# A change to a kernel

A Trainium2 kernel in raw Bass. Each change is traced through the code before it is run; then its result is given, and at the end why.

## The inputs

From the reference program:

~~~python
D_MODEL = 1024
BATCH = 1
SEQ = 512
DEPTH = 1
CHUNK = 64
N_META = 16
N_PAD = CHUNK - N_META
EPS = 1e-6
SSD_EXPAND = 2
SSD_D_INNER = SSD_EXPAND * D_MODEL
SSD_HEAD_DIM = 64
SSD_N_HEADS = SSD_D_INNER // SSD_HEAD_DIM
SSD_N_GROUPS = 8
SSD_HEADS_PER_GROUP = SSD_N_HEADS // SSD_N_GROUPS
SSD_D_STATE = 128
SSD_CONV_W = 4
SSD_CONV_DIM = SSD_D_INNER + 2 * SSD_N_GROUPS * SSD_D_STATE
SC_WIDTH = D_MODEL
SC_CONV_W = 3
N_BRANCH = 2
PEER_HEADS = 8
PEER_N_KEYS = 128
PEER_N_EXPERTS = PEER_N_KEYS * PEER_N_KEYS
PEER_D_KEY = 256
PEER_HALF = PEER_D_KEY // 2
PEER_TOPK = 16
PEER_BLOCK = CHUNK
PROJ_SIZES = (
    SSD_D_INNER,
    SSD_D_INNER,
    SSD_N_GROUPS * SSD_D_STATE,
    SSD_N_GROUPS * SSD_D_STATE,
    SSD_N_HEADS,
    SC_WIDTH,
    SC_WIDTH,
    SC_WIDTH,
    N_BRANCH * D_MODEL,
)
PROJ_TOTAL = sum(PROJ_SIZES)
MIX_WIDTH = D_MODEL
ATTN_WIDTH = MIX_WIDTH // 2
N_HEADS = 8
HEAD_DIM = ATTN_WIDTH // N_HEADS
POOL_WIDTH = MIX_WIDTH - ATTN_WIDTH
def setup_inputs(seed=0):
    out = dict(first_inputs(seed))
    for name, value in second_inputs(seed + 1).items():
        if name != "x":
            out[name + "_2"] = value
    return out
def setup_inputs(seed=0):
    import zlib
    import numpy as np
    out = dict(_drawn_inputs(seed))
    spreads = {}
    factors = {'ssd_conv_b': 3.663, 'ssd_d': 12.163, 'ssd_norm': 3.027, 'ln_ffn': 3.686}
    for name, (base, spread) in spreads.items():
        noise = np.random.default_rng([zlib.crc32(name.encode()), seed]).standard_normal(out[name].shape)
        drawn = base * np.exp(spread * noise) if base else spread * noise
        out[name] = __import__('jax').numpy.asarray(drawn.astype(out[name].dtype))
    for name, factor in factors.items():
        out[name] = (out[name] * factor).astype(out[name].dtype)
    return out
~~~

## The kernel

This version passes the check below. Parts that the changes do not touch are left out, as marked.

~~~python
from contextlib import ExitStack
import numpy as np
import concourse.bass as bass
from concourse import mybir
F32 = mybir.dt.float32
U32 = mybir.dt.uint32
ALU = mybir.AluOpType
ACT = mybir.ActivationFunctionType
AX = mybir.AxisListType
MUL, ADD, SUB = ALU.mult, ALU.add, ALU.subtract
T = 512
NT = 4
META = 16
L = META + T
WSLOT = 3072
G = 8
NEG = -3.0e38
class Queue:
    def __init__(self, sem, chain):
        self.sem, self.chain, self.n, self.items, self.seen = sem, chain, 0, [], {}
        self.cost = 0.0
        self.stream, self.tail, self.base = "main", {}, None
    def waits(self, after):
        need = {}
        def walk(x):
            if x is None:
                return
            if isinstance(x, tuple) and len(x) == 2 and isinstance(x[1], int):
                s, v = x
                if need.get(id(s), (s, 0))[1] < v:
                    need[id(s)] = (s, v)
            else:
                for y in x:
                    walk(y)
        walk(after)
        for k, (s, v) in need.items():
            if self.seen.get(k, 0) < v:
                self.seen[k] = v
                self.items.append(("wait", s, v))
    def __call__(self, fn, *after, mark=True):
        if self.chain:
            back = self.tail.get(self.stream, 0) if self.base is None else self.base
            if back:
                after = after + ((self.sem, back),)
        self.waits(after)
        if mark:
            self.n += 1
            self.tail[self.stream] = self.n
            self.items.append(("op", fn, self.sem, 1))
            return (self.sem, self.n)
        self.items.append(("op", fn, None, 0))
        return None
    def last(self):
        return (self.sem, self.tail.get(self.stream, 0) if self.chain else self.n)
    def apart(self, to=None):
        self.base = self.tail.get(self.stream, 0) if to is None else to
    def together(self):
        self.base = None
    def emit(self, eng):
        for it in self.items:
            if it[0] == "wait":
                eng.wait_ge(it[1], it[2])
            else:
                ins = it[1](eng)
                if it[2] is not None:
                    ins.then_inc(it[2], it[3])
class Lane:
    def __init__(self, sem):
        self.sem, self.n = sem, 0
    def start(self, queue, fn, *after):
        queue.waits((after, (self.sem, self.n) if self.n else None))
        self.n += 16
        queue.items.append(("op", fn, self.sem, 16))
        return (self.sem, self.n)
def b3(ap, n):
    return ap.unsqueeze(2).to_broadcast([ap.shape[0], ap.shape[1], n])
def bmid(ap, n):
    return ap.unsqueeze(1).to_broadcast([ap.shape[0], n, ap.shape[1]])
VEC = {}
# ... lines 80 to 84 left out
NVEC = _o
CON = {"ident": (0, 128), "ut": (128, 256), "sl": (256, 384), "neg": (384, 512), "ones": (512, 640),
       "iota": (640, 656), "rc": (656, 720)}
NCON = 720
NW = 3
NR = 8
ASPLIT = ((0, 2), (2, 4))
BSPLIT = ((0, 2), (2, 3), (3, 4))
EW = 1.3
VW = 1.5
SX = 1.6
def build(nc, A, out):
    ctx = ExitStack()
    with ctx:
        sem = lambda n: ctx.enter_context(nc.semaphore(n))
        sbx = lambda cx, n, s, d=F32: cx.enter_context(nc.sbuf_tensor(n, s, d))
        sb = lambda n, s, d=F32: sbx(ctx, n, s, d)
        V, S, P, Gp, D = (Queue(sem("s_dve"), True), Queue(sem("s_act"), True), Queue(sem("s_pe"), False),
                          Queue(sem("s_pool"), True), Queue(sem("s_sp"), False))
# ... lines 104 to 106 left out
        C = {k: con[:, a:b] for k, (a, b) in CON.items()}
        W = {k: vec[:, a:b] for k, (a, b) in VEC.items()}
# ... lines 109 to 119 left out
        junk = sb("junk", [128, 1024])
        eidx = sb("eidx", [128, NT, 128], U32)
        gate = sb("gate", [128, NT, 128])
        ring = [sb(f"ring{i}", [128, 1024]) for i in range(NR)]
        u2 = sb("u2", [128, 1024])
# ... lines 125 to 132 left out
        bank = [ctx.enter_context(nc.psum_tensor(f"ps{i}", [128, 512], F32)) for i in range(8)]
        bfree = [None] * 8
        wlane, wfree, wn = [lane(f"wl{i}") for i in range(NW)], [None] * NW, [0]
        rl, rf = [lane(f"rl{i}") for i in range(NR)], [None] * NR
        turn = {"lo": 0, "hi": 0}
        def take(which="lo"):
            i = turn[which] % 4 + (4 if which == "hi" else 0)
            turn[which] += 1
            return i, bfree[i]
        def fence():
            return [q.last() for q in (V, S, P) if q.n]
        def weights(src, n, *after):
            i = wn[0] % NW
            wn[0] += 1
            tok = wlane[i].start(D, lambda e: e.dma_start(wr[i][:, 0:n], src), wfree[i], after)
            return i, wr[i], tok
        def size(ap):
            n = 1
            for x in ap.shape[1:]:
                n *= x
            return n
        def mm(o, l, r, start, stop, *after, mark=False):
            P.cost += max(64, size(r)) / 600.0
            return P(lambda e: e.matmul(o, l, r, start=start, stop=stop, skip_group_check=True), *after, mark=mark)
        def tr(o, i, idn, *after, mark=False):
            P.cost += 0.12
            return P(lambda e: e.transpose(o, i, idn), *after, mark=mark)
        def vts(o, i, a, b, o0, o1=None, *after):
            V.cost += 0.07 + size(i) / 1500.0
            return V(lambda e: e.tensor_scalar(o, i, a, b, o0, **({} if o1 is None else {"op1": o1})), *after)
        def vtt(o, a, b, op, *after):
            V.cost += 0.07 + size(a) / 960.0
            return V(lambda e: e.tensor_tensor(o, a, b, op), *after)
        def stt(o, a, s, b, op0, op1, *after):
            V.cost += 0.07 + size(a) / 960.0
            return V(lambda e: e.scalar_tensor_tensor(out=o, in0=a, scalar=s, in1=b, op0=op0, op1=op1), *after)
        def act(o, i, f, *after, **kw):
            return S(lambda e: e.activation(o, i, f, **kw), *after)
        def copy(o, i, *after):
            V.cost += 0.07 + size(i) / 960.0
            return V(lambda e: e.tensor_copy(o, i), *after)
        def mset(o, v, *after):
            return V(lambda e: e.memset(o, v), *after)
        def recip(o, i, *after):
            return V(lambda e: e.reciprocal(o, i), *after)
        def red(o, i, op, *after):
            V.cost += 0.07 + size(i) / 960.0
            return V(lambda e: e.tensor_reduce(o, i, AX.X, op), *after)
        def top8(v8, i8, x, drop, *after):
            V.cost += (3 if drop else 2) * (0.1 + size(x) / 960.0)
            V(lambda e: e.max(v8, x), *after)
            r = V(lambda e: e.max_index(i8, v8, x))
            if drop:
                r = V(lambda e: e.match_replace(out=x, in_to_replace=v8, in_values=x, imm_value=NEG))
            return r
        def load(name, o, src, *after):
            return lane(name).start(D, lambda e: e.dma_start(o, src), *after)
        def store(ln, o, src, *after):
            return ln.start(S, lambda e: e.dma_start(o, src), *after)
        def rsqrt(o, ss, tmp, inv_n, *after):
            v, a = tmp
            t = vts(v, ss, inv_n, 1e-6, MUL, ADD, *after)
            t = act(a, v, ACT.Ln, t)
            t = act(a, a, ACT.Exp, scale=-0.5)
            vtt(o, a, a, MUL, t)
            vtt(o, o, v, MUL)
            vts(o, o, -0.5, 1.5, MUL, ADD)
            return vtt(o, o, a, MUL)
        def softplus(o, x, tmp, *after):
            e, w, l = tmp
            vts(l, x, -1.0, None, MUL, None, *after)
            t = vtt(l, l, x, ALU.min)
            t = act(e, l, ACT.Exp, t)
            t = vts(w, e, 1.0, None, ADD, None, t)
            t = act(l, w, ACT.Ln, t)
            vts(w, w, -1.0, None, ADD, None, t)
            vts(o, w, 0.0, None, ALU.is_equal)
            vtt(l, l, o, ADD)
            vtt(w, w, o, ADD)
            recip(w, w)
            vtt(l, l, w, MUL)
            vtt(l, l, e, MUL)
            vts(o, x, 0.0, None, ALU.max)
            return vtt(o, o, l, ADD)
        def merge(*streams):
            live = [[0.0, s, x] for s, x in streams if s is not None]
            while live:
                one = min(live, key=lambda x: x[0])
                p, v = P.cost, V.cost
                if next(one[1], None) is None:
                    live.remove(one)
                    continue
                one[0] += max(P.cost - p, V.cost - v) + one[2]
                yield True
        t_con = load("l_con", con[:], A["con"])
        t_vec = load("l_vec", vec[:], A["vec"])
        t_x = [load(f"l_x{t}", h2[:, t, :], A["x"][128 * t:128 * t + 128, :]) for t in range(2)]
        t_wdt = load("l_wdt", wdt[:], A["wdt"])
        got = {}
        def mixer(t0, t1):
# ... lines 233 to 236 left out
            chunks = ([(0, 16, None)] if m0 else []) + [(m0 + 128 * c, 128, c) for c in range(nt)]
            nc_ = len(chunks)
            f = fence()
            with ExitStack() as pa:
# ... lines 241 to 272 left out
                mset(sm[:], 1.0, f)
                for q, (src, w_, col, tk) in enumerate(srcs):
                    tt = act(junk[0:w_, :], src, ACT.Square, f, tk, V.last(), P.last() if P.n else None,
                             accum_out=sm[0:w_, q:q + 1])
                rsqrt(sm[:, 8:12], sm[:, 0:4], (sm[:, 16:20], sm[:, 24:28]), 1.0 / 1024, tt)
                for q, (src, w_, col, tk) in enumerate(srcs):
                    tk = vts(junk[0:w_, :], src, sm[0:w_, 8 + q:9 + q], None, MUL, None, P.last() if P.n else None)
                    for kk in (0, 4):
                        i, fr = take()
                        for k in range(kk, kk + 4):
                            m = tr(bank[i][:, (k - kk) * 128:(k - kk) * 128 + w_], junk[0:w_, k * 128:(k + 1) * 128],
                                   ident[0:w_, 0:w_], fr, tk, t_con, mark=(k == kk + 3))
                        S.apart()
                        for k in range(kk, kk + 4):
# ... lines 287 to 291 left out
                if m0:
                    ta = act(aneg[:], W["alog"], ACT.Exp, t_vec)
                    vts(aneg[:], aneg[:], -1.0, None, MUL, None, ta)
                mset(dt[:], 0.0)
                i, fr = take()
                for c, (col, w_, _) in enumerate(chunks):
                    for k in range(8):
                        m = mm(bank[i][0:w_, 32 * c:32 * c + 32], uT[:, k, col:col + w_], wdt[:, 32 * k:32 * k + 32],
                               k == 0, k == 7, tu, fr, t_wdt, mark=(k == 7))
                for c, (col, w_, _) in enumerate(chunks):
                    td = vtt(dt[0:w_, c, :], bank[i][0:w_, 32 * c:32 * c + 32], W["dtb"][0:w_, :], ADD, m)
                bfree[i] = td
                dflat, aflat = dt[:].rearrange("p c h -> p (c h)"), av[:].rearrange("p c h -> p (c h)")
                softplus(aflat, dflat, [x[:] for x in sp])
                copy(dflat, aflat)
                ta = vtt(av[:], dt[:], bmid(aneg[:], nc_), MUL)
                i, fr = take()
                for c, (col, w_, _) in enumerate(chunks):
                    mm(bank[i][0:w_, 32 * c:32 * c + 32], ut[0:w_, 0:w_], av[0:w_, c, :], c == 0, True, ta, fr)
                for c, (col, w_, _) in enumerate(chunks):
                    m = mm(bank[i][:, 256 + 32 * c:288 + 32 * c], ones[0:w_, :], av[0:w_, c, :], False, True, mark=True)
                mset(te[:], 0.0)
                for c, (col, w_, _) in enumerate(chunks):
                    copy(ac[0:w_, c, :], bank[i][0:w_, 32 * c:32 * c + 32], m)
                    t1 = vtt(te[0:w_, c, :], bank[i][0:w_, 256 + 32 * c:288 + 32 * c], ac[0:w_, c, :], SUB)
                for c, (col, w_, _) in enumerate(chunks):
                    act(ea[0:w_, c, :], ac[0:w_, c, :], ACT.Exp, t1)
                    act(te[0:w_, c, :], te[0:w_, c, :], ACT.Exp)
                    t_dec = act(et[:, c, :], bank[i][:, 256 + 32 * c:288 + 32 * c], ACT.Exp)
                bfree[i] = t_dec
                yield True
                f_y = fence()
                def conv_in(hst, width):
                    b = cnt[0] % 3
                    cnt[0] += 1
                    if m0:
                        tk = mset(xp[b][:, 0:width], 0.0, xpf[b])
                    else:
                        tk = copy(xp[b][:, 0:width], hst, xpf[b])
                    return b, xp[b], tk
                def short_units(j):
                    k_ = {}
                    def product(s_):
                        if s_ == 2:
                            k_["w"] = weights(A["wsc"][j], 3072)
                        wi, w, tw = k_["w"]
                        off = m0 if s_ == 0 else 0
                        i, fr = take()
                        for k in range(8):
                            m = mm(bank[i][:, 0:n - off], w[:, k * 384 + s_ * 128:k * 384 + s_ * 128 + 128],
                                   uT[:, k, off:n], k == 0, k == 7, fr, tw, tu, mark=(k == 7))
                        if s_ == 0:
                            wfree[wi] = m
                        k_[s_] = (i, m)
                    def keep_x():
                        i, m = k_[2]
                        bfree[i] = k_["x"] = act(xs_[:], bank[i][:, 0:n], ACT.Copy, m, got.get("xs_"), f)
                    def times():
                        i, m = k_[1]
                        b, x, _ = conv_in(hsc[:, j, :], 2)
                        bfree[i] = got["xs_"] = vtt(x[:, 2:2 + n], bank[i][:, 0:n], xs_[:], MUL, k_["x"], m)
                        copy(hsc[:, j, :], x[:, n:n + 2])
                        sw, cv = W["scw"], tmpy[:, 0:nr]
                        vts(cv, x[:, m0:m0 + nr], sw[:, 3 * j:3 * j + 1], None, MUL)
                        for k in (1, 2):
                            xpf[b] = stt(cv, x[:, m0 + k:m0 + k + nr], sw[:, 3 * j + k:3 * j + k + 1], cv, MUL, ADD)
                    def finish():
                        i, m = k_[0]
                        bfree[i] = vtt(scT[:, j, :], bank[i][:, 0:nr], tmpy[:, 0:nr], MUL, m)
# ... lines 361 to 367 left out
                    def product(s_):
                        if s_ in (0, 3):
                            k_["w"] = weights(A["wg"][g, s_ // 3], 3072)
                        wi, w, tw = k_["w"]
                        so = 128 * s_ if s_ < 3 else 0
                        i, fr = take()
                        for k in range(8):
                            m = mm(bank[i][:, 0:n], w[:, k * 384 + so:k * 384 + so + 128], uT[:, k, :], k == 0, k == 7,
                                   fr, tw, tu, mark=(k == 7))
                        if s_ == 2:
                            wfree[wi] = m
                        k_[s_] = (i, m)
# ... lines 380 to 394 left out
                    def smooth(s_):
                        k_["xc"] = act(xg[:, s_, :], xg[:, s_, :], ACT.Silu, k_[("v", s_)],
                                       bias=W["convb"][:, 4 * g + s_:4 * g + s_ + 1])
                    def z_product():
                        wi, w, tw = k_["w"]
                        i, fr = take()
                        for c in range(nt):
                            for k in range(8):
                                m = mm(bank[i][:, 256 * c:256 * c + 256], uT[:, k, m0 + 128 * c:m0 + 128 * c + 128],
                                       w[:, k * 384 + 128:k * 384 + 384], k == 0, k == 7, fr, tw, mark=(k == 7))
                        wfree[wi] = m
                        k_["z"] = (i, m)
                    def z_keep():
                        i, m = k_["z"]
                        bfree[i] = k_["tz"] = act(zs[g % 2][:].rearrange("p a b -> p (a b)"), bank[i][:, 0:256 * nt],
                                                  ACT.Silu, m, v_done[g % 2], f)
                        for j in range(2):
                            k_["td"] = act(dD[g % 2][:, j, :], ident, ACT.Copy, pe_done[g % 2], f,
                                           scale=W["dskip"][:, 2 * g + j:2 * g + j + 1])
                    def ready():
                        cur[g] = (k_["xc"], k_["tz"], k_["td"])
                    def unit(s_):
                        return (lambda: product(s_), lambda: convolve(s_), lambda: smooth(s_))
                    return [unit(s_) for s_ in range(4)] + [(z_product, z_keep, ready)]
                def pipeline(units):
                    for q in range(len(units) + 2):
                        for lag in range(3):
                            if 0 <= q - lag < len(units) and units[q - lag][lag] is not None:
                                units[q - lag][lag]()
                        yield True
                def scan(g):
                    xg, zg, dg = xc[g % 2], zs[g % 2], dD[g % 2]
                    t_xc, t_z, t_d = cur[g]
                    free = got.get("scan")
                    real = [(c, col, q) for c, (col, w_, q) in enumerate(chunks) if q is not None]
                    tms, ts_, tx, tb, txw = {}, {}, {}, {}, {}
                    def slopes(c, q):
                        S.apart()
                        for h in range(4):
                            ts_[q] = act(sla[q][:, h, :], sl, ACT.Copy, ta, free, f,
                                         scale=av[:, c, 4 * g + h:4 * g + h + 1])
                        S.together()
                    def turn_chunk(c, col, w_):
                        i, fr = take("hi")
                        for s_ in range(3):
                            m = tr(bank[i][0:w_, s_ * 128:s_ * 128 + 128], xg[:, s_, col:col + w_], ident, fr, t_xc,
                                   mark=(s_ == 2))
                        return i, m
                    def keep_chunk(c, w_, i, m):
                        S.apart()
                        tb[c] = act(btm[c][0:w_, :], bank[i][0:w_, 256:384], ACT.Copy, m, free, f)
                        for h in range(4):
                            bfree[i] = tx[c] = act(xdt[c][0:w_, 64 * h:64 * h + 64], bank[i][0:w_, 64 * h:64 * h + 64],
                                                   ACT.Copy, ta, scale=dt[0:w_, c, 4 * g + h:4 * g + h + 1])
                        S.together()
                        txw[c] = vtt(xw[c][0:w_, :].rearrange("p (h e) -> p h e", h=4),
                                     xdt[c][0:w_, :].rearrange("p (h e) -> p h e", h=4),
                                     b3(te[0:w_, c, 4 * g:4 * g + 4], 64), MUL, tx[c], t_dec)
                    for c, col, q in real:
                        slopes(c, q)
                    held = {}
                    for c, (col, w_, q) in enumerate(chunks):
                        held[c] = turn_chunk(c, col, w_)
                        yield True
                        if q is not None:
                            i, fr = take("hi")
                            for h in range(4):
# ... lines 462 to 465 left out
                        yield True
                        if q is not None:
                            i, m = held[("d", q)]
                            bfree[i] = tms[q] = act(mt[:, q].rearrange("p a b -> p (a b)"), bank[i][:], ACT.Exp, m,
                                                    free, f)
                    for c, col, q in real:
# ... lines 472 to 474 left out
                        bfree[i] = vtt(cbm[q][:], bank[i][:, 0:128], ut, MUL, m)
                        tms[q] = vtt(mt[:, q], mt[:, q], bmid(cbm[q][:], 4), MUL, tms[q])
                        if q == 0:
                            yield True
                    for c, (col, w_, q) in enumerate(chunks):
                        i2, fr = take("hi")
                        m2 = mm(bank[i2][:, 0:256], btm[c][0:w_, :], xw[c][0:w_, :], True, True, fr, txw[c], tb[c],
                                mark=True)
                        if q is not None:
                            yield True
                            i, fr = take("hi")
# ... lines 486 to 502 left out
                            S.together()
                            bfree[i2] = got[("st", g)] = vtt(st[:, g, :], st[:, g, :], bank[i2][:, 0:256], ADD, tst, m2)
                            bfree[i] = vtt(yc, yc, bank[i][:, 0:256], ADD, tyo)
                            ty = v_done[g % 2] = vtt(yc, yc, zg[:, q, :], MUL, t_z)
                            yield True
                            got["ss"] = act(junk[:, 0:256], yc, ACT.Square, ty, accum_out=ss[:, q, g:g + 1])
                        else:
                            bfree[i2] = got[("st", g)] = copy(st[:, g, :], bank[i2][:, 0:256], m2)
                    pe_done[g % 2] = m
                    got["scan"] = [m, got[("st", g)]]
                for step in range(G + 1):
                    lead = (group_units(step) if step < G else []) + (short_units(step - 1) if step else [])
                    yield from merge((pipeline(lead), 0.001), (scan(step - 1) if step else None, SX))
                pb.close()
                f2 = fence()
                ynT = sbx(pa, f"ynT_{t0}", [128, 16, nr])
                g1 = sbx(pa, f"g1_{t0}", [128, 2, nr])
                t_sc = V.last()
                rsqrt(rs[0][:], ss[:].rearrange("p c g -> p (c g)"), (rs[1][:], rs[2][:]), 1.0 / 256, got["ss"])
                for c in range(nt):
                    yv = yh[:, c, :].rearrange("p (g e) -> p g e", g=8)
                    t_y = vtt(yv, yv, b3(rs[0][:, 8 * c:8 * c + 8], 256), MUL)
                for j in range(16):
                    i, fr = take(("lo", "hi")[j % 2])
# ... lines 527 to 531 left out
                    yield True
                t_free = P.last()
                for j in range(8):
                    wi, w, tw = weights(A["wgate"][j], 2048)
                    wi2, w2, tw2 = weights(A["wso"][j], 3072)
                    ps = []
                    for q_, (kn, rhs, wv, tv, base) in enumerate((
                            (8, uT, w, tw, 0), (8, uT, w, tw, 1024), (16, ynT, w2, tw2, 0), (8, scT, w2, tw2, 2048))):
                        i, fr = take(("lo", "hi")[j % 2])
# ... lines 541 to 545 left out
                        if q_ == 1:
                            wfree[wi] = P.last()
                        ps.append((i, m))
                        yield True
                    wfree[wi2] = P.last()
                    for q_ in range(2):
                        i, m = ps[q_]
                        bfree[i] = tg = act(g1[:, q_, :], bank[i][:, 0:nr], ACT.Sigmoid, m, got.get("g1"), f2)
                    i, m = ps[2]
                    bfree[i] = vtt(g1[:, 0, :], g1[:, 0, :], bank[i][:, 0:nr], MUL, m, tg)
                    i, m = ps[3]
                    bfree[i] = vtt(g1[:, 1, :], g1[:, 1, :], bank[i][:, 0:nr], MUL, m)
                    got["g1"] = t_mg = vtt(mg[:, j, :], g1[:, 0, :], g1[:, 1, :], ADD, t_free)
                    yield True
                for hf in range(4):
                    wi, w, tw = weights(A["wo"][hf], 2048)
                    for t in range(nt):
                        i, fr = take()
                        for k in range(8):
                            m = mm(bank[i][:, 0:256], mg[:, k, 128 * t:128 * t + 128], w[:, 256 * k:256 * k + 256],
                                   k == 0, k == 7, fr, tw, t_mg, mark=(k == 7))
                        hv = h2[:, t0 + t, 256 * hf:256 * hf + 256]
                        bfree[i] = got["h2"] = vtt(hv, hv, bank[i][:, 0:256], ADD, m)
                        yield True
                    wfree[wi] = P.last()
        def turned(dst, gvec, t0, t1, rs_out, *after):
            for t in range(t0, t1):
                tt = act(junk[:], h2[:, t, :], ACT.Square, after, P.last(), V.last(), accum_out=sm[:, t:t + 1])
            nt = t1 - t0
            rsqrt(rs_out, sm[:, t0:t1], (sm[:, 16:16 + nt], sm[:, 24:24 + nt]), 1.0 / 1024, tt)
            for t in range(t0, t1):
                tk = vts(junk[:], h2[:, t, :], rs_out[:, t - t0:t - t0 + 1], None, MUL, None, P.last())
                for kk in (0, 4):
                    i, fr = take()
                    for k in range(kk, kk + 4):
                        m = tr(bank[i][:, (k - kk) * 128:(k - kk) * 128 + 128], junk[:, k * 128:(k + 1) * 128], ident,
                               fr, tk, mark=(k == kk + 3))
                    S.apart()
                    for k in range(kk, kk + 4):
                        tu = act(dst[:, k, 128 * (t - t0):128 * (t - t0) + 128],
                                 bank[i][:, (k - kk) * 128:(k - kk) * 128 + 128], ACT.Copy, m, scale=gvec[:, k:k + 1])
                    S.together()
                    bfree[i] = got["turned"] = tu
                yield True
        def choose(t0, t1):
            nt = t1 - t0
            nr = 128 * nt
            f = fence()
            with ExitStack() as pa:
                bb = lambda nm, s, d=F32: sbx(pa, f"{nm}_{t0}", s, d)
                u2T = bb("u2T", [128, 8, nr])
                q_sb = [bb(f"q_sb{i}", [128, nr]) for i in range(2)]
                s_sb = [bb(f"s_sb{i}", [128, nr]) for i in range(2)]
                sv = bb("sv", [128, nt, 16, 16])
                si = bb("si", [128, nt, 16, 16], U32)
                sif = bb("sif", [128, 16, 16])
                cand = bb("cand", [128, 8, 256])
                cv = bb("cv", [128, 8, 16])
                ci = bb("ci", [128, 8, 16], U32)
                cx = [bb(f"cx{i}", [128, 8, 16]) for i in range(3)]
                cu = bb("cu", [128, 8, 16], U32)
                rd = bb("rd", [128, 8])
                yield from turned(u2T, W["lnffn"], t0, t1, rs2[:, t0:t1], f)
                tu = got["turned"]
                for hj in range(16):
                    if hj % 2 == 0:
                        wi, w, tw = weights(A["wq"][hj // 2], 2304)
                    i, fr = take()
                    for k in range(8):
                        c0 = (hj % 2) * 1024 + k * 128
                        m = mm(bank[i][:, 0:nr], w[:, c0:c0 + 128], u2T[:, k, :], k == 0, k == 7, fr, tw, tu,
                               mark=(k == 7))
                    qq, s2 = q_sb[hj % 2], s_sb[hj % 2]
                    bfree[i] = tq = act(qq[:], bank[i][:, 0:nr], ACT.Copy, m, got.get(("qq", hj % 2)), f)
                    i, fr = take("hi")
                    for t in range(nt):
                        m = mm(bank[i][:, 128 * t:128 * t + 128], qq[:, 128 * t:128 * t + 128],
                               w[:, 2048 + 128 * (hj % 2):2176 + 128 * (hj % 2)], t == 0, True, fr, tq,
                               mark=(t == nt - 1))
                    got[("qq", hj % 2)] = m
                    if hj % 2 == 1:
                        wfree[wi] = P.last()
                    bfree[i] = tsb = act(s2[:], bank[i][:, 0:nr], ACT.Copy, m, got.get(("s_sb", hj % 2)), f)
                    for t in range(nt):
                        for r_ in range(2):
                            got[("s_sb", hj % 2)] = top8(sv[:, t, hj, 8 * r_:8 * r_ + 8], si[:, t, hj, 8 * r_:8 * r_ + 8],
                                                         s2[:, 128 * t:128 * t + 128], r_ == 0, tsb)
                        yield True
                for t in range(nt):
                    copy(sif[:], si[:, t])
                    s4 = sv[:, t].rearrange("p (h j) k -> p h j k", j=2)
                    i4 = sif[:].rearrange("p (h j) k -> p h j k", j=2)
                    for h in range(8):
                        cd = cand[:, h, :].rearrange("p (a b) -> p a b", a=16)
                        vtt(cd, b3(s4[:, h, 0, :], 16), bmid(s4[:, h, 1, :], 16), ADD)
                        for r_ in range(2):
                            top8(cv[:, h, 8 * r_:8 * r_ + 8], ci[:, h, 8 * r_:8 * r_ + 8], cand[:, h, :], r_ == 0)
                        yield True
                    red(rd[:], cv[:], ALU.max)
                    gt = gate[:, t0 + t, :].rearrange("p (h k) -> p h k", h=8)
                    tg = vtt(gt, cv[:], b3(rd[:], 16), SUB)
                    tg = act(gate[:, t0 + t, :], gate[:, t0 + t, :], ACT.Exp, tg)
                    vts(cu[:], ci[:], 4, None, ALU.logical_shift_right)
                    copy(cx[0][:], cu[:])
                    vts(cu[:], ci[:], 15, None, ALU.bitwise_and)
                    copy(cx[1][:], cu[:])
                    for half in range(2):
                        for h in range(8):
                            oh = cand[:, h, :].rearrange("p (a b) -> p a b", a=16)
                            vtt(oh, b3(cx[half][:, h, :], 16), bmid(C["iota"], 16), ALU.is_equal)
                            vtt(oh, oh, bmid(i4[:, h, half, :], 16), MUL)
                            if h % 4 == 3:
                                yield True
                        red(cx[half][:].rearrange("p h k -> p (h k)"),
                            cand[:].rearrange("p h (a b) -> p (h a) b", b=16), ADD)
                    stt(cx[2][:], cx[0][:], 128.0, cx[1][:], MUL, ADD)
                    got[("e", t0 + t)] = copy(eidx[:, t0 + t, :], cx[2][:].rearrange("p h k -> p (h k)"))
                    red(rd[:], gt, ADD, tg)
                    recip(rd[:], rd[:])
                    vtt(gt, gt, b3(rd[:], 16), MUL)
                    done.add(("chosen", t0 + t))
                    yield True
        def gather(n, t, which, k):
            s_ = n % NR
            src = A[which]
            return rl[s_].start(Gp, lambda e: e.indirect_dma_start(
                ring[s_][:], None, src, bass.IndirectOffsetOnAxis(ap=eidx[:, t, k:k + 1], axis=0)),
                got[("e", t)], rf[s_])
        def dot(j_, a, b, o, *after):
            V.cost += 1.1
            return V(lambda e: e.tensor_tensor_reduce(j_, a, b, 1.0, 0.0, MUL, ADD, o), *after)
        def experts():
            jobs = [(t, w, k) for t in range(NT) for w in ("pu", "pv") for k in range(128)]
            toks = []
            def ahead(n):
                while len(toks) < min(n + NR, len(jobs)) and ("chosen", jobs[len(toks)][0]) in done:
                    toks.append(gather(len(toks), *jobs[len(toks)]))
            for n, (t, which, k) in enumerate(jobs):
                if which == "pu" and k == 0:
                    yield ("chosen", t)
                    if n == 0:
                        ahead(0)
                    tu = stt(u2[:], h2[:, t, :], rs2[:, t:t + 1], rowa[:], MUL, MUL, t_rowa, got[("e", t)])
                    past = [tu[1], tu[1]]
                if len(toks) <= n:
                    ahead(n)
                s_ = n % NR
                if which == "pu":
                    V.apart(past[-2])
                    rf[s_] = dot((junke, acc)[k % 2][:], ring[s_][:], u2[:], dots[:, k:k + 1], toks[n])
                    V.together()
                elif k == 0:
                    ta = act(wgt[:], dots[:], ACT.Gelu, V.last())
                    vtt(wgt[:], wgt[:], gate[:, t, :], MUL, ta)
                    rf[s_] = vts(acc[:], ring[s_][:], wgt[:, 0:1], None, MUL, None, toks[n])
                    past = [rf[s_][1] - 1] * 2
                else:
                    V.apart(past[-2])
                    if k == 1:
                        rf[s_] = vts(junke[:], ring[s_][:], wgt[:, 1:2], None, MUL, None, toks[n])
                    else:
                        a_ = (acc, junke)[k % 2]
                        rf[s_] = stt(a_[:], ring[s_][:], wgt[:, k:k + 1], a_[:], MUL, ADD, toks[n])
                    V.together()
                past.append(rf[s_][1])
                nx = len(toks)
                if nx < len(jobs) and nx == n + NR and ("chosen", jobs[nx][0]) in done:
                    toks.append(gather(nx, *jobs[nx]))
                if which == "pv" and k == 127:
                    vtt(acc[:], acc[:], junke[:], ADD)
                    th = vtt(h2[:, t, :], h2[:, t, :], acc[:], ADD)
                    tt = act(acc[:], h2[:, t, :], ACT.Square, th, accum_out=se[:, 0:1])
                    rsqrt(se[:, 1:2], se[:, 0:1], (se[:, 2:3], se[:, 3:4]), 1.0 / 1024, tt)
# ... lines 719 to 721 left out
        def second(t0, t1, kv):
# ... lines 723 to 727 left out
            with ExitStack() as pa:
# ... lines 729 to 741 left out
                ao = ab("ao", [128, 512])
                yield from turned(hT, W["n1"], t0, t1, sm[:, 40:40 + nt], f)
                tu = got["turned"]
                for s3 in range(6):
                    wi, w, tw = weights(A["wqku"][s3], 2048)
                    for s_ in range(2):
# ... lines 748 to 753 left out
                        if s3 < 2:
                            bfree[i] = act(qT[:, j, :], bank[i][:, 0:nr], ACT.Copy, m, f, scale=0.125)
                            continue
                        if s3 < 4:
                            bfree[i] = t_qk = act(kT[:, j, q0:q0 + nr], bank[i][:, 0:nr], ACT.Copy, m, f)
                            continue
                        if t0 == 0:
                            mset(up[:, 0:16], 0.0, P.last(), f)
                        else:
                            copy(up[:, 0:16], uh[:, j, :], P.last(), f)
                        bfree[i] = copy(up[:, 16:16 + nr], bank[i][:, 0:nr], m)
                        copy(uh[:, j, :], up[:, nr:nr + 16])
                        prev, d = up, 1
                        for lv in range(j + 1):
                            o = wb[lv % 2]
                            vtt(o[:, 2 * d - 1:16 + nr], prev[:, 2 * d - 1:16 + nr], prev[:, d - 1:16 + nr - d], ADD)
                            prev = o
                            d *= 2
                        pl = wb[(j + 1) % 2]
                        h_ = 0
                        if t0 == 0:
                            vtt(pl[:, 16:32], prev[:, 16:32], C["rc"][:, 16 * j:16 * j + 16], MUL)
                            h_ = 16
                        vts(pl[:, 16 + h_:16 + nr], prev[:, 16 + h_:16 + nr], 1.0 / d, None, MUL)
                        tp = vtt(up[:, 16:16 + nr], pl[:, 16:16 + nr], up[:, 16:16 + nr], SUB)
                        i, fr = take("hi")
                        m = mm(bank[i][:, 0:nr], wpl[:, 128 * j:128 * j + 128], up[:, 16:16 + nr], True, True, fr,
# ... lines 781 to 783 left out
                        yield True
                    wfree[wi] = P.last()
                for hf in range(2):
                    wi, w, tw = weights(A["wv2"][hf], 2048)
                    for t in range(nt):
# ... lines 789 to 793 left out
                        yield True
                    wfree[wi] = P.last()
                i, fr = take()
                for t in range(nt):
# ... lines 798 to 800 left out
                x3 = xx[:].rearrange("p (t h) -> p t h", t=nt)
                vtt(x3, bank[i][:, 0:8 * nt].rearrange("p (t h) -> p t h", t=nt), bmid(W["bf"], nt), ADD, m)
                bfree[i] = vts(xx[:], xx[:], -1.0, None, MUL)
                t_lf = softplus(lf[:, t0:t1, :].rearrange("p t h -> p (t h)"), xx[:], [q_[:] for q_ in sp])
                i, fr = take()
                for t in range(t0, t1):
                    for jt in range(t + 1):
                        m = mm(bank[i][:, 8 * (t - t0):8 * (t - t0) + 8], ut if jt == t else ones, lf[:, jt, :],
                               jt == 0, jt == t, fr, t_lf, mark=(jt == t))
                bfree[i] = vts(cq[:].rearrange("p t h -> p (t h)"), bank[i][:, 0:8 * nt], -1.0, None, MUL, None, m)
                for h in range(8):
                    i, fr = take()
# ... lines 813 to 821 left out
                def front(t, h, b):
# ... lines 823 to 828 left out
                    m = mm(ps[:, kn - 128:kn], ident, neg, False, True, mark=True)
                    bfree[i] = vtt(lg[b][:, 0:kn], ps[:, 0:kn], cb[:, h, 0:kn], ADD, m, t_cb, held.get(("lg", b)))
                    red(mxx[:, b:b + 1], lg[b][:, 0:kn], ALU.max)
                    vtt(mxx[:, 2 + b:3 + b], mxx[:, b:b + 1], cq[:, t - t0, h:h + 1], ADD)
                    tb = vtt(mxx[:, 4 + b:5 + b], cq[:, t - t0, h:h + 1], mxx[:, 2 + b:3 + b], SUB)
                    held[("e", b)] = act(lg[b][:, 0:kn], lg[b][:, 0:kn], ACT.Exp, tb, bias=mxx[:, 4 + b:5 + b],
                                         accum_out=den[:, h:h + 1] if t % 2 == 0 else mxx[:, 8 + h:9 + h])
                def back(t, h, b):
# ... lines 837 to 884 left out
            with ExitStack() as pa:
# ... lines 886 to 932 left out
                yield True
                S.waits([got.get(("ob", b)) for b in range(2)])
                got["out"] = act(junk[:, 0:1], sm[:, 0:1], ACT.Copy, V.last(), P.last())
        done = set()
        def main():
            for t0, t1 in ASPLIT:
                yield from mixer(t0, t1)
                yield from choose(t0, t1)
            with ExitStack() as pk:
                bk = lambda nm, s: sbx(pk, nm, s)
                kv = (bk("kT", [128, 4, T]), bk("vt", [128, NT, 512]), bk("cb", [128, 8, T]), bk("lf", [128, NT, 8]),
                      bk("uh", [128, 4, 16]), [lane(f"ol{i}") for i in range(2)])
                for t0, t1 in BSPLIT:
                    yield ("h3", t1 - 1)
                    yield from second(t0, t1, kv)
# ... lines 948 to 953 left out
        while any(g is not None for g in gens):
# ... lines 955 to 968 left out
            else:
                clock[1] += EW
        S.waits([got.get(("ob", b)) for b in range(2)])
        block = ctx.enter_context(nc.Block())
        block.sync(lambda e: D.emit(e))
# ... lines 974 to 981 left out
    def tiles(m, cols, kt):
        return m[:, :, cols].transpose(1, 0, 2).reshape(128, -1)
    def rows(v):
        return np.broadcast_to(v.reshape(1, -1), (128, v.size))
    def fm(v, n):
        return v.reshape(n, 128).T
# ... lines 988 to 1045 left out
def kernel(**inputs):
    import concourse.bacc as bacc
    from concourse.bass_utils import run_bass_kernel_spmd
    nc = bacc.Bacc("TRN2", target_bir_lowering=False, num_devices=1)
    arrays = laid_out(inputs)
    A = {k: nc.dram_tensor("in_" + k, a.shape, F32, kind="ExternalInput").ap() for k, a in arrays.items()}
    out = nc.dram_tensor("out_0", (T, 1024), F32, kind="ExternalOutput").ap()
    build(nc, A, out)
    r = run_bass_kernel_spmd(nc, [{"in_" + k: a for k, a in arrays.items()}], core_ids=[0])
    return r.results[0]["out_0"].reshape(1, T, 1024)
~~~

## The check

Each version is built for the chip and then run in the instruction-level simulator with its race detector on. The run must end, and the outputs must be finite and agree with the reference within bounds. A version can fail by a data race, a semaphore race, a deadlock, NaN or inf, wrong values, a read of memory that it has not written, or a refusal by the build. The simulator fills memory that was never written with NaN and refuses most reads of bytes that still belong to an earlier tile.

## Change 1, to the kernel above

~~~diff
--- before.py
+++ after.py
@@ -178,13 +178,18 @@
         def red(o, i, op, *after):
             V.cost += 0.07 + size(i) / 960.0
             return V(lambda e: e.tensor_reduce(o, i, AX.X, op), *after)
-        def top8(v8, i8, x, drop, *after):
-            V.cost += (3 if drop else 2) * (0.1 + size(x) / 960.0)
-            V(lambda e: e.max(v8, x), *after)
-            r = V(lambda e: e.max_index(i8, v8, x))
-            if drop:
-                r = V(lambda e: e.match_replace(out=x, in_to_replace=v8, in_values=x, imm_value=NEG))
-            return r
+        def side_by_side(*parts):
+            start = V.tail.get(V.stream, 0)
+            home, live = V.stream, list(enumerate(parts))
+            for q, _ in live:
+                V.tail[q] = start
+            while live:
+                for q, p_ in list(live):
+                    V.stream = q
+                    if next(p_, None) is None:
+                        live.remove((q, p_))
+            V.stream = home
+            V.tail[home] = max(V.tail[q] for q in range(len(parts)))
         def load(name, o, src, *after):
             return lane(name).start(D, lambda e: e.dma_start(o, src), *after)
         def store(ln, o, src, *after):
@@ -598,13 +603,35 @@
                 s_sb = [bb(f"s_sb{i}", [128, nr]) for i in range(2)]
                 sv = bb("sv", [128, nt, 16, 16])
                 si = bb("si", [128, nt, 16, 16], U32)
-                sif = bb("sif", [128, 16, 16])
-                cand = bb("cand", [128, 8, 256])
-                cv = bb("cv", [128, 8, 16])
-                ci = bb("ci", [128, 8, 16], U32)
+                sif = bb("sif", [128, nt, 16, 16])
+                cand = bb("cand", [128, nt, 256])
+                cv = bb("cv", [128, nt, 8, 16])
+                ci = bb("ci", [128, nt, 8, 16], U32)
+                cu = [bb(f"cu{i}", [128, 8, 16], U32) for i in range(2)]
                 cx = [bb(f"cx{i}", [128, 8, 16]) for i in range(3)]
-                cu = bb("cu", [128, 8, 16], U32)
+                oh = [bb(f"oh{i}", [128, 8, 256]) for i in range(2)]
                 rd = bb("rd", [128, 8])
+                t_s = [None, None]
+                def top16(v16, i16, x, tk):
+                    for r_ in range(2):
+                        v8, i8 = v16[:, 8 * r_:8 * r_ + 8], i16[:, 8 * r_:8 * r_ + 8]
+                        V.cost += 0.1 + size(x) / 960.0
+                        V(lambda e, v8=v8: e.max(v8, x), tk)
+                        yield True
+                        V.cost += 0.1 + size(x) / 960.0
+                        V(lambda e, v8=v8, i8=i8: e.max_index(i8, v8, x))
+                        yield True
+                        if r_ == 0:
+                            V.cost += 0.1 + size(x) / 960.0
+                            V(lambda e, v8=v8: e.match_replace(out=x, in_to_replace=v8, in_values=x, imm_value=NEG))
+                            yield True
+                def pairs(t, h):
+                    copy(sif[:, t, 2 * h:2 * h + 2, :], si[:, t, 2 * h:2 * h + 2, :])
+                    yield True
+                    vtt(cand[:, t, :].rearrange("p (a b) -> p a b", a=16), b3(sv[:, t, 2 * h, :], 16),
+                        bmid(sv[:, t, 2 * h + 1, :], 16), ADD)
+                    yield True
+                    yield from top16(cv[:, t, h, :], ci[:, t, h, :], cand[:, t, :], None)
                 yield from turned(u2T, W["lnffn"], t0, t1, rs2[:, t0:t1], f)
                 tu = got["turned"]
                 for hj in range(16):
@@ -626,43 +653,56 @@
                     if hj % 2 == 1:
                         wfree[wi] = P.last()
                     bfree[i] = tsb = act(s2[:], bank[i][:, 0:nr], ACT.Copy, m, got.get(("s_sb", hj % 2)), f)
-                    for t in range(nt):
-                        for r_ in range(2):
-                            got[("s_sb", hj % 2)] = top8(sv[:, t, hj, 8 * r_:8 * r_ + 8], si[:, t, hj, 8 * r_:8 * r_ + 8],
-                                                         s2[:, 128 * t:128 * t + 128], r_ == 0, tsb)
-                        yield True
+                    t_s[hj % 2] = tsb
+                    yield True
+                    if hj % 2 == 0:
+                        continue
+                    h = hj // 2
+                    side_by_side(*[top16(sv[:, t, hj - 1 + j, :], si[:, t, hj - 1 + j, :],
+                                         s_sb[j][:, 128 * t:128 * t + 128], t_s[j])
+                                   for t in range(nt) for j in range(2)])
+                    got[("s_sb", 0)] = got[("s_sb", 1)] = V.last()
+                    yield True
+                    side_by_side(*[pairs(t, h) for t in range(nt)])
+                    yield True
                 for t in range(nt):
-                    copy(sif[:], si[:, t])
-                    s4 = sv[:, t].rearrange("p (h j) k -> p h j k", j=2)
-                    i4 = sif[:].rearrange("p (h j) k -> p h j k", j=2)
-                    for h in range(8):
-                        cd = cand[:, h, :].rearrange("p (a b) -> p a b", a=16)
-                        vtt(cd, b3(s4[:, h, 0, :], 16), bmid(s4[:, h, 1, :], 16), ADD)
-                        for r_ in range(2):
-                            top8(cv[:, h, 8 * r_:8 * r_ + 8], ci[:, h, 8 * r_:8 * r_ + 8], cand[:, h, :], r_ == 0)
-                        yield True
-                    red(rd[:], cv[:], ALU.max)
-                    gt = gate[:, t0 + t, :].rearrange("p (h k) -> p h k", h=8)
-                    tg = vtt(gt, cv[:], b3(rd[:], 16), SUB)
-                    tg = act(gate[:, t0 + t, :], gate[:, t0 + t, :], ACT.Exp, tg)
-                    vts(cu[:], ci[:], 4, None, ALU.logical_shift_right)
-                    copy(cx[0][:], cu[:])
-                    vts(cu[:], ci[:], 15, None, ALU.bitwise_and)
-                    copy(cx[1][:], cu[:])
-                    for half in range(2):
-                        for h in range(8):
-                            oh = cand[:, h, :].rearrange("p (a b) -> p a b", a=16)
-                            vtt(oh, b3(cx[half][:, h, :], 16), bmid(C["iota"], 16), ALU.is_equal)
-                            vtt(oh, oh, bmid(i4[:, h, half, :], 16), MUL)
-                            if h % 4 == 3:
+                    i4 = sif[:, t].rearrange("p (h j) k -> p h j k", j=2)
+                    def soft():
+                        gt = gate[:, t0 + t, :].rearrange("p (h k) -> p h k", h=8)
+                        red(rd[:], cv[:, t], ALU.max)
+                        yield True
+                        tg = vtt(gt, cv[:, t], b3(rd[:], 16), SUB)
+                        tg = act(gate[:, t0 + t, :], gate[:, t0 + t, :], ACT.Exp, tg)
+                        yield True
+                        for _ in range(4):
+                            yield True
+                        red(rd[:], gt, ADD, tg)
+                        yield True
+                        recip(rd[:], rd[:])
+                        yield True
+                        vtt(gt, gt, b3(rd[:], 16), MUL)
+                    def index(half):
+                        if half == 0:
+                            vts(cu[0][:], ci[:, t], 4, None, ALU.logical_shift_right)
+                        else:
+                            vts(cu[1][:], ci[:, t], 15, None, ALU.bitwise_and)
+                        yield True
+                        copy(cx[half][:], cu[half][:])
+                        yield True
+                        for hh in (0, 4):
+                            o4 = oh[half][:, hh:hh + 4, :].rearrange("p h (a b) -> p (h a) b", b=16)
+                            vtt(o4, b3(cx[half][:, hh:hh + 4, :].rearrange("p h k -> p (h k)"), 16),
+                                bmid(C["iota"], 64), ALU.is_equal)
+                            yield True
+                            for h in range(hh, hh + 4):
+                                q4 = oh[half][:, h, :].rearrange("p (a b) -> p a b", b=16)
+                                vtt(q4, q4, bmid(i4[:, h, half, :], 16), MUL)
                                 yield True
                         red(cx[half][:].rearrange("p h k -> p (h k)"),
-                            cand[:].rearrange("p h (a b) -> p (h a) b", b=16), ADD)
+                            oh[half][:].rearrange("p h (a b) -> p (h a) b", b=16), ADD)
+                    side_by_side(index(0), index(1), soft())
                     stt(cx[2][:], cx[0][:], 128.0, cx[1][:], MUL, ADD)
                     got[("e", t0 + t)] = copy(eidx[:, t0 + t, :], cx[2][:].rearrange("p h k -> p (h k)"))
-                    red(rd[:], gt, ADD, tg)
-                    recip(rd[:], rd[:])
-                    vtt(gt, gt, b3(rd[:], 16), MUL)
                     done.add(("chosen", t0 + t))
                     yield True
         def gather(n, t, which, k):
~~~

### Trace

1. The hunks, in order.
 - Helper hunk: `top8` goes. `side_by_side` is new; it edits `V.stream` and `V.tail` only.
 - Allocation hunk in `choose`: `sif`, `cv`, `ci` gain an `nt` dimension, `cand` becomes `[128, nt, 256]`, `cu` becomes a pair, `oh` is a new pair of `[128, 8, 256]`. `t_s`, `top16` and `pairs` are new.
 - Key loop hunk: the two score sets of a head go through `top16` together, followed by `pairs`.
 - Final hunk: `soft()` and `index(half)` run side by side and replace the serial gate and index code; the gate normalisation moves ahead of the `eidx` copy.

2. `side_by_side` bookkeeping. With home tail 100 and four parts, `V.tail[0..3] = 100`. First round: op 101 on stream 0, 102 on 1, 103 on 2 and 104 on 3, each asking for `(sem, 100)`. Second round: 105 asks for 101, 106 for 102, and so on. The last ops run inside the `next` call that returns None, after `V.stream = q` was set, so they stay in their stream. At the end `V.tail[home]` is the maximum index, and a following op waits for it. The loop iterates over `list(live)`, so the removal is safe. No outer yield occurs inside, so `experts` cannot enter while `V.stream` is changed.

3. Can a wait for 101 be met by 102's increment? The Trainium skill's page on TensorE says that ACT and DVE queues are strict FIFO, and the DVE page says a following op does not start until the pipe empties unless it is not held. Every V op increments by one through one queue, and the order relied on is the one `V.apart(past[-2])` already encodes: a wait on index n-2 with n-1 in flight. An argument that needs no such order covers the final join, the one before `stt`: with no yield between, a wait for the maximum index there needs every increment issued so far. For the in-between waits and the joins followed by a yield, in-order completion on one strict FIFO engine makes count 101 mean op 101. The `seen` skip only drops a wait whose value, or a larger one, was already met. Closed, with that reliance noted.

4. Does DVE read-after-write have a wait in each stream? The skill's DVE page warns that DRAIN alone does not protect it. `top16` does max, `max_index`, `match_replace`, max, `max_index`; each asks for its stream tail, so `v8` and `x` are always waited on. Across streams, `x` is `s_sb[j][:, 128 * t:128 * t + 128]` with j in 0..1 and t in 0..1, four disjoint ranges; `sv` and `si` are indexed by `t` and `hj - 1 + j`, disjoint too.

5. Do deferred lambdas catch changed variables? They execute at `emit`. `v8` and `i8` are bound as defaults; `x` is a parameter of each generator and never reassigned. `vtt`, `copy`, `vts` and `red` bind their operands as parameters. `soft` and `index` read `t` and `i4` while consumed in the same trip. Closed.

6. `s_sb` reuse. hj=0: ACT writes `s_sb[0]`, `t_s[0]` is kept, then `continue`. hj=1: `s_sb[1]`, `t_s[1]`; four streams run, each with the token `t_s[j]` of its `s_sb[j]`. Then `got[("s_sb", 0)] = got[("s_sb", 1)] = V.last()`, the joined tail. hj=2 writes `s_sb[0]` after that token. The last trip, hj=15, works the same. `wfree` and `("qq", ...)` remain, and the `continue` comes after the bank is released through `bfree[i] = tsb`. No removed wait matters.

7. `pairs(t, h)`. h=0: the copy converts `si[:, t, 0:2, :]`, whose writers are finished by the home join. Then `cand[:, t, :]` takes the sum of `sv[:, t, 0, :]` and `sv[:, t, 1, :]`, and `top16` writes `cv[:, t, 0, :]` and `ci[:, t, 0, :]`. h=1 rewrites `cand[:, t, :]`; its start tail is past the h=0 readers. At h=7, rows 14 and 15 of `sif` complete the buffer. All of `cv`, `ci` and `sif` are written before the final loop reads them.

8. Shapes in `index`. `o4` is `[128, 64, 16]` over four heads of 256 contiguous values; `b3` of the 64 flattened `cx` values is `[128, 64, 16]`, and `bmid(C["iota"], 64)` matches. `q4` is `[128, 16, 16]`, multiplied by `i4[:, h, half, :]`, which is row `2*h + half` of `sif[:, t]`. For hh=0 heads 0 to 3 are made, for hh=4 heads 4 to 7; the last `red` sums b over `[128, 128, 16]` into `cx[half]`. Half 0 uses the shift by 4 and half 1 the mask 15. The same numbers as the serial version result. All operands start at partition 0 in SBUF.

9. Do `index(0)`, `index(1)` and `soft` share writable bytes? `cu[half]`, `cx[half]` and `oh[half]` are separate; `rd` and `gate` belong to `soft`. `ci`, `cv` and `sif` are only read. In `soft`, ACT's Exp waits on the subtraction's `tg`, and `red(rd[:], gt, ADD, tg)` waits on Exp. The subtraction read `rd` earlier in that stream. ACT needs only already queued V ops, so no cycle forms.

10. Does `experts` see a finished gate? The `vtt(gt, gt, ...)` now has a smaller index than the joined tail, and `stt`, then `copy` to `eidx`, follow it. `got[("e", t)]` therefore covers the gate as well. `gather` waits for the same token. The next t rewrites `cx` and `oh` after the home tail. The left-out driver may name streams; integer names would only receive later indices, which wait for more.

11. Space. The replaced set was 1024+8192+512+512+512 = 10752 bytes; now 2048+2048+1024+1024+1024+16384 = 23552. With `u2T` 8192, `q_sb`, `s_sb`, `sv`, `si` 8192, `cx` 1536 and `rd` 32, `choose` holds about 41504 bytes. The mixer, already fitting, holds `ynT` 16384 and `g1` 2048 in its own scope, beside `yh`, `uT` and `scT` at about 33280 more, 51712 together. The declarations of the last three are left out, so their scope is unseen, but their shapes follow from use.

12. Aliasing over freed mixer memory: `turned` passes `f` to its ACT ops, whose token leads V, and all new buffers are V-written afterwards. The next phase's `fence()` takes the home tail, past every stream.

13. Weighing. No printed step leaves an unordered overlap, an unwritten read or a changed value. The riskiest access is the next read or overwrite after parallel streams, such as ACT refilling `s_sb[0]`; `V.tail[home] = max(...)` with `V.last()` closes it. The remaining doubt is the space total and the left-out scheduler. A pass is expected.

Verdict before the run: it passes the check (chance of passing: 88 in 100).

### Result

The version passed the check.

## Why change 1 passed

A near version read memory that it had not written, or went out of bounds:

~~~text
RuntimeError: Attempt to read data for sbuf tensor si_0 (id: 91) accessed memory that's potentially conflicting with
  - scT_0 (line 100, 
~~~

From that version to this one:

~~~diff
--- before.py
+++ after.py
@@ -617,12 +617,12 @@
                         v8, i8 = v16[:, 8 * r_:8 * r_ + 8], i16[:, 8 * r_:8 * r_ + 8]
                         V.cost += 0.1 + size(x) / 960.0
-                        V(lambda e: e.max(v8, x), tk)
+                        V(lambda e, v8=v8: e.max(v8, x), tk)
                         yield True
                         V.cost += 0.1 + size(x) / 960.0
-                        V(lambda e: e.max_index(i8, v8, x))
+                        V(lambda e, v8=v8, i8=i8: e.max_index(i8, v8, x))
                         yield True
                         if r_ == 0:
                             V.cost += 0.1 + size(x) / 960.0
-                            V(lambda e: e.match_replace(out=x, in_to_replace=v8, in_values=x, imm_value=NEG))
+                            V(lambda e, v8=v8: e.match_replace(out=x, in_to_replace=v8, in_values=x, imm_value=NEG))
                             yield True
                 def pairs(t, h):
~~~

The easiest place to break is the move from `top8` to `top16`. `Queue` stores each operation and calls it only in `emit`, through `ins = it[1](eng)`. Python closures read a loop variable when called. In `top8`, `v8` and `i8` were parameters, so every call had its own pair. In `top16` they are locals reassigned by `for r_ in range(2)`.

The version that passed freezes them: `lambda e, v8=v8, i8=i8: e.max_index(i8, v8, x)`, likewise for `max` and `match_replace`. `x` and `tk` are never reassigned.

The near version lacks these defaults. At emission both rounds see the slices left by `r_ == 1`, columns 8 to 15. Columns 0 to 7 of each `si` row, and of `sv`, are then written by nothing. The first reader in `pairs` is `copy(sif[:, t, 2 * h:2 * h + 2, :], si[:, t, 2 * h:2 * h + 2, :])`. The message names a read of `si_0` whose bytes conflict with `scT_0`, the mixer's earlier tensor. That this copy is the reader is likely, since the printed message names no instruction.

The deciding rule comes from the code, deferred calls with Python's late binding; the check's refusal of bytes from an earlier tile exposes it. The wait tokens were the same in both versions.

The trace in hindsight. Step 5 decided it: "`v8` and `i8` are bound as defaults" is exactly the difference from the near version. One sentence of step 2 is too wide: "The last ops run inside the `next` call that returns None" holds for `index` and `soft`, but `top16`, and so `pairs`, yields once more after its last `max_index`, and its final `next` queues nothing. The slip is harmless, since that last op was queued under its own stream as well. The recounts hold: 10752 bytes replaced, 23552 new, 41504 for `choose`, and 51712 for the mixer tensors listed.

Step 13 ranked the refill of `s_sb[0]` as the riskiest access; the near run shows that the binding was the sharper one. Steps 10, 11 and 12 touched left-out lines: the driver's streams and the scopes of mixer tensors. The run settles for the checker that space sufficed, that the streams raised no race, and that no cycle formed. Step 3's in-order reliance on the chip stays not run.

To carry over. When a helper with parameters is inlined into a generator loop that queues lambdas for later emission, check that each loop-reassigned operand is bound in the lambda, and that every slice is still written before its first read.
